# A change to a kernel

A Trainium2 kernel in raw Bass. Each change is traced through the code before it is run; then its result is given, and at the end why.

## The inputs

From the reference program:

~~~python
D_MODEL = 1024
BATCH = 1
SEQ = 1024
DEPTH = 2
CHUNK = 64
HEAD_DIM = 64
MIX_WIDTH = D_MODEL
H_A = 4
BAND_A = 9
REL_CLIP = 128
H_B = 4
KV_B = 2
WINDOW_B = 128
BAND_B = WINDOW_B // CHUNK
H_C = 4
DQK_C = HEAD_DIM // 2
DV_C = HEAD_DIM
H_D = 4
H_IDX = 4
D_IDX = 32
TOPK_MAX = 256
Q_BLOCK = 128
D_FF = 4 * D_MODEL
ROPE_THETA = 10000.0
LN_EPS = 1e-5
DEEPNORM_ALPHA = (2 * DEPTH) ** 0.25
DEEPNORM_BETA = (8 * DEPTH) ** -0.25
IN_SIZES = (
    H_A * HEAD_DIM, H_A * HEAD_DIM, H_A * HEAD_DIM,
    H_B * HEAD_DIM, KV_B * HEAD_DIM, KV_B * HEAD_DIM,
    H_C * 2 * DQK_C, H_C * 2 * DQK_C, H_C * DV_C,
    H_D * HEAD_DIM, HEAD_DIM, HEAD_DIM,
    H_IDX * D_IDX, D_IDX, H_IDX,
)
P_IN = sum(IN_SIZES)
kernel_name = "hybrid_chunk_causal_headgroups"
_drawn_inputs = setup_inputs
def setup_inputs(seed: int = 0) -> dict:
    key = jax.random.key(seed)
    ks = jax.random.split(key, 11)
    f32 = jnp.float32
    return {
        "x": jax.random.normal(ks[0], (BATCH, SEQ, D_MODEL), f32),
        "w_in": jax.random.normal(ks[1], (DEPTH, D_MODEL, P_IN), f32) * D_MODEL ** -0.5,
        "rel_bias": jax.random.normal(ks[2], (DEPTH, H_A, 2 * REL_CLIP + 1), f32) * 0.1,
        "sinks": jax.random.normal(ks[3], (DEPTH, H_B), f32) * 0.5,
        "diff_lambda": jax.random.normal(ks[4], (DEPTH, 4, DQK_C), f32) * 0.1,
        "diff_subln_g": 1.0 + 0.02 * jax.random.normal(ks[5], (DEPTH, DV_C), f32),
        "w_out": jax.random.normal(ks[6], (DEPTH, MIX_WIDTH, D_MODEL), f32) * (MIX_WIDTH ** -0.5 * DEEPNORM_BETA),
        "ln_g": 1.0 + 0.02 * jax.random.normal(ks[7], (DEPTH, 2, D_MODEL), f32),
        "ln_b": 0.02 * jax.random.normal(ks[8], (DEPTH, 2, D_MODEL), f32),
        "w_up": jax.random.normal(ks[9], (DEPTH, D_MODEL, D_FF), f32) * D_MODEL ** -0.5,
        "w_down": jax.random.normal(ks[10], (DEPTH, D_FF, D_MODEL), f32) * (D_FF ** -0.5 * DEEPNORM_BETA),
    }
def setup_inputs(seed=0):
    import zlib
    import numpy as np
    out = dict(_drawn_inputs(seed))
    spreads = {}
    factors = {'rel_bias': 32.944, 'sinks': 8.0, 'diff_lambda': 6.775, 'diff_subln_g': 8.0}
    for name, (base, spread) in spreads.items():
        noise = np.random.default_rng([zlib.crc32(name.encode()), seed]).standard_normal(out[name].shape)
        drawn = base * np.exp(spread * noise) if base else spread * noise
        out[name] = __import__('jax').numpy.asarray(drawn.astype(out[name].dtype))
    for name, factor in factors.items():
        out[name] = (out[name] * factor).astype(out[name].dtype)
    return out
~~~

## The kernel

This version passes the check below. Parts that the changes do not touch are left out, as marked.

~~~python
from contextlib import ExitStack
import numpy as np
import concourse.bass as bass
from concourse import mybir
F32 = mybir.dt.float32
F32R = mybir.dt.float32r
BF16 = mybir.dt.bfloat16
I32 = mybir.dt.int32
U8 = mybir.dt.uint8
ALU = mybir.AluOpType
ACT = mybir.ActivationFunctionType
AX_X = mybir.AxisListType.X
D_MODEL, SEQ, DEPTH, CHUNK, HD = 1024, 1024, 2, 64, 64
P = 128
TILES = SEQ // P
KT = D_MODEL // P
H = 4
D_FF = 4 * D_MODEL
BAND_A, REL_CLIP = 9, 128
TOPK = 256
H_IDX, D_IDX = 4, 32
DQK_C = 32
LN_EPS = 1e-5
ALPHA = (2 * DEPTH) ** 0.25
BIG = 1e30
W = 512
BLK = 256
A_Q, A_K, A_V = 0, 256, 512
B_Q, B_K, B_V = 768, 1024, 1152
C_Q, C_K, C_V = 1280, 1536, 1792
D_Q, D_K, D_V = 2048, 2304, 2368
I_Q, P_IN = 2432, 2596
N_ABC, N_D, N_I = D_Q, I_Q - D_Q, P_IN - I_Q
GROUPS = [(I_Q, P_IN), (D_Q, I_Q)] + [(W * j, W * j + W) for j in (2, 3, 1, 0)]
RING = 4
RAW_RING = 3
BAND_T = 5
A_W = BAND_T * P
B_W = 2 * P
FF_CHUNKS = D_FF // W
FIRST_SEL = TOPK // P
SEL = list(range(FIRST_SEL, TILES))
SEL_N = [P * (i + 1) for i in SEL]
SEL_AT = [sum(SEL_N[:j]) for j in range(len(SEL))]
NSEL = len(SEL)
BY_DVE, BY_ACT = [4, 3, 1], [5, 2, 0]
COL = {j: c for c, j in enumerate(BY_DVE + BY_ACT)}
TAKE_AFTER = {10: 2, 23: 3}
SLAB_OUT = KT * len(GROUPS)
SLAB_UP0 = SLAB_OUT + 2 * 2 * KT
LAST = FF_CHUNKS - 1
N_SLABS = SLAB_UP0 + 2 * KT + 2 * KT * LAST + 2 * KT
def slab_up(c):
    return SLAB_UP0 if c == 0 else SLAB_UP0 + 2 * KT * c
def hidden_place(n):
    c, b = divmod(n, 8)
    half, f = divmod(b, 4) if c == 0 else (b % 2, b // 2)
    return c, f, half
def down_place(n):
    c, b = divmod(n, 16)
    if c < LAST:
        return c, b // 8, b % 8, b % 8
    half, col, t = b // 8, b // 4 % 2, b % 4
    return c, col, 4 * half + t, 4 * col + t
def slab_down(c):
    return SLAB_UP0 + 2 * KT * (c + 1) + (KT if c < LAST else 0)
def turn_bank(n):
    return 2 * (n % 4) + 1 if n >= 40 else n % 4
# ... lines 69 to 81 left out
def _plan_releases():
    used, out, sums = 0, [], {}
    for start, n, name, tail in sorted(slab_runs()):
        assert start == len(out)
        for _ in range(n - len(tail)):
            used += 1
            out.append(("w_used", used))
        for events in tail:
            sums[name] = sums.get(name, 0) + events
            out.append((name, sums[name]))
    assert len(out) == N_SLABS
    return out
RELEASE = _plan_releases()
HEADS = [(kind, h) for kind in "CABD" for h in range(H)]
UNITS = [(hd, i) for hd in range(len(HEADS)) for i in range(TILES)]
S_OF = []
for _hd, _i in UNITS:
    _n = 1 + (S_OF[-1][-1] if S_OF else -1)
    S_OF.append([_n, _n + 1] if HEADS[_hd][0] == "C" else [_n])
UNIT_OF = [u for u, ss in enumerate(S_OF) for _ in ss]
N_UNITS, N_S = len(UNITS), len(UNIT_OF)
PB = 5
C_UNITS = H * TILES
STACK_DMAS = {"C": 12, "A": 5, "B": 5, "D": 5}
STACK_SLAB = SLAB_OUT + RING
def stacked_count(hd):
    return 16 * sum(STACK_DMAS[HEADS[g][0]] for g in range(hd % 2, hd + 1, 2))
def key_tiles(kind, i):
    return range({"A": max(0, i - BAND_T + 1), "B": max(0, i - 1), "C": 0, "D": 0}[kind], i + 1)
def tile_groups(kind, i):
    t = list(key_tiles(kind, i))
    return [t[j:j + 4] for j in range(0, len(t), 4)]
TURNS = []
QK_TURN, P_TURN, P_SLOT = {}, {}, {}
def _plan_turns():
    def qk(p):
        for j in range(4):
            QK_TURN[p, j] = len(TURNS)
            TURNS.append(("qk", p, j))
    qk(0)
    slot = 0
    for u, (hd, i) in enumerate(UNITS):
        for g in range(len(tile_groups(HEADS[hd][0], i))):
            P_TURN[u, g], P_SLOT[u, g] = len(TURNS), slot
            slot += 1
            TURNS.append(("p", u, g))
        if next_pair_after(u):
            qk(hd // 2 + 1)
def next_pair_after(u):
    return u % (2 * TILES) == TILES + 1 and u // (2 * TILES) + 1 < len(HEADS) // 2
_plan_turns()
def n_groups(u):
    return len(tile_groups(HEADS[UNITS[u][0]][0], UNITS[u][1]))
def last_turn(u):
    return P_TURN[u, n_groups(u) - 1]
def last_slot(u):
    return P_SLOT[u, n_groups(u) - 1]
def build(nc, x_in, w_in, bias_in, sinks_in, lam_in, subln_in, w_out, ln_g, ln_b, w_up, w_down,
          ident_in, cs64_in, cs32_in, bmask_in, lam0_in, selc_in, resid, out):
    with ExitStack() as ctx:
        sem_names = """w_hi w_lo w_used t_ready t_hi t_lo p_ready p_out i_rope i_turned i_out
            i_ready i_relu i_acc roped qk_ready p_turned s_ready s_scored s_exp c_mixed pv_group
            o_out mix_done o_ready o_sum x_loaded gb_loaded ln_done u_ready u_relu u_square
            u_hi u_lo d_ready d_sum stored misc_loaded bias_loaded bias_ready chain lam_exp lam_dot
            k_candidate k_counted
            qk_hi qk_lo ik_hi ik_lo i_stacked""".split()
        S = {n: ctx.enter_context(nc.semaphore(n)) for n in sem_names}
        w_loaded = [ctx.enter_context(nc.semaphore(f"w_loaded{j}")) for j in range(RAW_RING)]
        stacked = [ctx.enter_context(nc.semaphore(f"stacked{j}")) for j in range(2)]
        const_loaded = ctx.enter_context(nc.semaphore("const_loaded"))
        x_first = ctx.enter_context(nc.semaphore("x_first"))
        at = [nc.sbuf_base]
        def region(n):
            at[0] = -(-at[0] // 32) * 32
            at[0] += n
            return at[0] - n
        def tensor(name, shape, dtype, offset=None):
            size = int(np.prod(shape[1:])) * mybir.dt.size(dtype)
            return nc.alloc_sbuf_tensor_at(name, [P] + list(shape[1:]), dtype,
                                           offset=region(size) if offset is None else offset)
        X0 = region(4 * SEQ * TILES + 512)
        x = tensor("x", [P, TILES, D_MODEL], F32, X0)
# ... lines 164 to 166 left out
        compared = tensor("compared", [P, 2, SEQ], U8)
        R1 = region(8 * D_MODEL * TILES)
        xhi = tensor("xhi", [P, KT, SEQ], F32R, R1)
        xlo = tensor("xlo", [P, KT, SEQ], F32R, R1 + 4 * KT * SEQ)
        mix = tensor("mix", [P, 4, TILES, W // 2], F32, R1)
        r = R1 + 4 * TILES * D_MODEL
        q_parts = [tensor(f"q_part{j}", [P, SEQ], F32R, r + 4 * SEQ * j) for j in range(2)]
        k_parts = [tensor(f"k_part{j}", [P, SEQ], F32R, r + 4 * SEQ * (2 + j)) for j in range(2)]
# ... lines 175 to 177 left out
        probT = [tensor(f"probT{j}", [P, W], F32, r + 4 * W * j) for j in range(3)]
        probT.append(tensor("probT3", [P, W], F32))
        assert r + 12 * W <= R1 + 8 * D_MODEL * TILES
        R2 = region(4 * TILES * (N_ABC + N_D))
        raw = tensor("raw", [P, N_ABC // BLK, TILES, BLK], F32, R2)
        blk_bytes = 4 * TILES * BLK
        iq_parts = [tensor(f"iq_part{j}", [P, SEQ], F32R, R2 + 4 * SEQ * j) for j in range(2)]
        ik_parts = [tensor(f"ik_part{j}", [P, SEQ], F32R, R2 + 4 * SEQ * (2 + j)) for j in range(2)]
# ... lines 186 to 196 left out
        wlo = [tensor(f"wlo{j}", [P, W], F32R) for j in range(RING)]
        V0 = region(16 * SEQ)
        rot1 = tensor("rot1", [P, SEQ], F32, V0)
        rot2 = tensor("rot2", [P, SEQ], F32, V0 + 4 * SEQ)
        relu_i = [tensor(f"relu_i{j}", [P, SEQ], F32, V0 + 4 * SEQ * (2 + j)) for j in range(2)]
        hidden = [tensor(f"hidden{j}", [P, W], F32, V0 + 4 * W * j) for j in range(4)]
        free_mix = [R1 + 4 * SEQ * j for j in range(4)]
        free_c = [R2 + 5 * blk_bytes + 4 * SEQ * j for j in range(3)]
        free_v = [V0, V0 + 4 * SEQ, V0 + 12 * SEQ, R1 + 3 * blk_bytes]
        stack_c = [[tensor(f"stack_c{s_}{j}", [P, SEQ], F32R, o) for j, o in enumerate(places)]
                   for s_, places in enumerate((free_mix, free_v))]
        stack_64 = [[tensor(f"stack_64{s_}{j}", [P, SEQ], F32R, o) for j, o in enumerate(places)]
                    for s_, places in enumerate((free_c, free_v[:3]))]
        squares = tensor("squares", [P, 4, BLK], F32, R2 + 5 * blk_bytes + 12 * SEQ)
        late1 = tensor("late1", [P, SEQ], F32, R2)
        late2 = tensor("late2", [P, SEQ], F32, R2 + 4 * SEQ)
        prob = [tensor(f"prob{j}", [P, SEQ], F32, X0 + score_bytes + 4 * SEQ * j) for j in range(4)]
        prob.append(tensor("prob4", [P, SEQ], F32, V0 + 8 * SEQ))
        assert score_bytes + 16 * SEQ <= 4 * SEQ * TILES + 512
        signs = tensor("signs", [P, 2, SEQ], BF16, X0 + score_bytes + 8 * SEQ)
        ident = tensor("ident", [P, P], F32)
        cs64 = tensor("cs64", [P, 2, TILES, 32], F32)
        cs32 = tensor("cs32", [P, 2, TILES, 16], F32)
        bmask = tensor("bmask", [P, B_W], F32)
        zero = tensor("zero", [P, 1], F32)
        selc = tensor("selc", [P, 3, NSEL], F32)
        sinks = tensor("sinks", [P, H], F32)
        nsinks = tensor("nsinks", [P, H], F32)
        lam4 = tensor("lam4", [P, 4, DQK_C], F32)
        lam0 = tensor("lam0", [P, 2], F32)
        subln = tensor("subln", [P, DV], F32)
        ldot = tensor("ldot", [P, 2], F32)
        lexp = tensor("lexp", [P, 2], F32)
        ldum = tensor("ldum", [P, DQK_C], F32)
        nlam = tensor("nlam", [P, 1], F32)
        wi = tensor("wi", [P, TILES, H_IDX], F32)
        count = tensor("count", [P, NSEL], F32)
        count2 = tensor("count2", [P, NSEL], F32)
        sgn = tensor("sgn", [P, NSEL], F32)
        rank = tensor("rank", [P, NSEL], F32)
        limit = tensor("limit", [P, NSEL], F32)
        cand2 = tensor("cand2", [P, NSEL], I32)
        cand = tensor("cand", [P, NSEL], I32)
        flip = tensor("flip", [P, NSEL], I32)
        thr = tensor("thr", [P, NSEL], F32)
        nmax = tensor("nmax", [P, 8], F32)
        rsum = tensor("rsum", [P, 8], F32)
        sinkp = tensor("sinkp", [P, 8], F32)
        rinv = tensor("rinv", [P, 2], F32)
        ratio = tensor("ratio", [P, 2], F32)
        bn = tensor("bn", [P, TILES, 2, 6], F32)
        mv = tensor("mv", [P, TILES, 2], F32)
        ms = tensor("ms", [P, 32], F32)
        rs1 = tensor("rs1", [P, 32], F32)
        rs2 = tensor("rs2", [P, 32], F32)
        rsi = tensor("rsi", [P, 32], I32)
        assert at[0] <= nc.sbuf_usable_end, (at[0], nc.sbuf_usable_end)
        ps = ctx.enter_context(nc.psum_tensor("ps", [P, 8, W], F32))
        def block(c0, n, t0=0, nt=TILES):
            return raw[:, c0 // BLK, t0:t0 + nt, c0 % BLK:c0 % BLK + n]
        first = ctx.enter_context(ExitStack())
        blk = first.enter_context(nc.Block())
        @blk.sync
        def _(sp):
            sp.dma_start(x[:], x_in.rearrange("b (t p) d -> p (b t) d", p=P)).then_inc(x_first, 16)
            sp.dma_start(resid, x_in.rearrange("b s d -> (b s) d")).then_inc(x_first, 16)
            sp.dma_start(ident[:], ident_in).then_inc(const_loaded, 16)
            sp.dma_start(cs64[:], cs64_in).then_inc(const_loaded, 16)
            sp.dma_start(cs32[:], cs32_in).then_inc(const_loaded, 16)
            sp.dma_start(bmask[:], bmask_in).then_inc(const_loaded, 16)
            sp.dma_start(selc[:], selc_in).then_inc(const_loaded, 16)
            sp.wait_ge(x_first, 32)
            sp.wait_ge(const_loaded, 80)
        @blk.vector
        def _(dve):
            nc.vector.memset(zero[:], 0.0).then_inc(S["chain"], 1)
            dve.wait_ge(S["chain"], 1)
# ... lines 274 to 280 left out
        def of_layer(a):
            n = len(a.shape)
            names = " ".join("abcdef"[:n])
            return a[bass.ds(layer, 1)].rearrange(f"{names} -> ({names[:3]}) {names[4:]}")
# ... lines 285 to 300 left out
        def _(sp):
            for dst, src in ((sinks[:], sinks_in), (subln[:], subln_in), (lam0[:], lam0_in)):
                sp.dma_start(dst, src[bass.ds(layer, 1)].partition_broadcast(P).rearrange("p a b -> p (a b)")
                             ).then_inc(S["misc_loaded"], 16)
            sp.dma_start(lam4[:], lam_in[bass.ds(layer, 1)].partition_broadcast(P).rearrange(
                "p a b c -> p (a b) c")).then_inc(S["misc_loaded"], 16)
            def stack(hd):
                kind, h = HEADS[hd]
                sp.wait_ge(S["qk_lo"], 4 * (hd // 2 + 1))
                if hd >= 2:
                    sp.wait_ge(S["s_ready"], S_OF[TILES * (hd - 1) - 1][-1] + 1)
                r0 = HD * (h % 2)
                if kind == "C":
# ... lines 314 to 338 left out
        def _(pool):
            for n in range(N_SLABS):
                _, _, a, b = slab_source(n)
                j, w, loaded = n % RING, b - a, wraw[n % RAW_RING][:, 0:b - a]
                pool.wait_ge(w_loaded[n % RAW_RING], 16 * (n // RAW_RING + 1))
                if n >= RING:
                    done, value = RELEASE[n - RING]
                    pool.wait_ge(S[done], value)
                nc.gpsimd.tensor_copy(whi[j][:, 0:w], loaded).then_inc(S["w_hi"], 1)
                pool.wait_ge(S["w_hi"], n + 1)
                nc.gpsimd.tensor_tensor(wlo[j][:, 0:w], loaded, whi[j][:, 0:w].bitcast(F32),
                                        ALU.subtract).then_inc(S["w_lo"], 1)
        @blk.tensor
        def _(pe):
            mm = nc.tensor.matmul
            def turn_stream(cols, base, tiles=range(TILES), before=lambda t: None):
                for t in tiles:
                    for c in range(2):
# ... lines 357 to 366 left out
            def of_x(t, k):
                return x[:, t, P * k:P * k + P]
            def of_mix(t, k):
                return mix[:, k // 2, t, P * (k % 2):P * (k % 2) + P]
# ... lines 371 to 388 left out
            def project(g):
                def free(t):
                    if g == 2:
                        pe.wait_ge(S["i_relu"], NSEL * H_IDX)
                    elif g > 0:
                        pe.wait_ge(S["p_out"], 8 * (g - 1) + t + 1)
                a, b = GROUPS[g]
                product(KT * g, b - a, xhi, xlo, free, S["p_ready"])
# ... lines 397 to 400 left out
            for j in range(4):
                for t in range(4):
                    tt = 4 * (j % 2) + t
                    n = P if j < 2 else D_IDX
                    last = nc.tensor.transpose(ps[0:n, j, P * t:P * t + P],
                                               raw_i[:, tt, P * (j // 2):P * (j // 2) + n], ident[:])
                last.then_inc(S["i_turned"], 1)
            pe.wait_ge(S["i_stacked"], 16 * 3 * (H_IDX + 1))
            for v in range(NSEL * H_IDX):
# ... lines 410 to 413 left out
                for c in range(0, n, W):
                    e = min(n, c + W)
                    last = mm(ps[:, bank + c // W, 0:e - c], iq[h][0:3 * D_IDX, P * i:P * i + P],
                              ik[0:3 * D_IDX, c:e], start=True, stop=True)
# ... lines 418 to 420 left out
            def turn_wait(n):
                if n < 2:
                    return
                what, a, b = TURNS[n - 2]
                if what == "qk":
                    pe.wait_ge(S["qk_lo"], 4 * a + b + 1)
                else:
                    pe.wait_ge(S["p_turned"], P_SLOT[a, b] + 1)
            def turn_qk(p):
                kind, h = HEADS[2 * p]
                q = {"A": A_Q, "B": B_Q, "C": C_Q, "D": 0}[kind] + HD * h
                k = {"A": A_K + HD * h, "B": B_K, "C": C_K + HD * h, "D": D_K - D_Q}[kind]
                for j in range(4):
                    n = QK_TURN[p, j]
                    turn_wait(n)
                    for t in range(4):
                        tt, c = 4 * (j % 2) + t, q if j < 2 else k
                        src = raw_d[:, tt, c:c + P] if kind == "D" else raw[:, c // BLK, tt, c % BLK:c % BLK + P]
                        last = nc.tensor.transpose(ps[:, 4 + n % 2, P * t:P * t + P], src, ident[:])
                    last.then_inc(S["qk_ready"], 1)
            def score(u):
                hd, i = UNITS[u]
# ... lines 443 to 446 left out
                n = P * (i + 1) - k0
                for m, s in enumerate(S_OF[u]):
                    if s >= 2:
                        pe.wait_ge(S["s_scored"], s - 1)
                    for c in range(0, n, W):
                        z = min(n, c + W)
                        o = ps[:, 2 * (s % 2) + c // W, 0:z - c]
                        at_q, at_k = slice(P * i, P * i + P), slice(k0 + c, k0 + z)
                        if kind == "C":
                            q, k = stack_c[hd % 2][2 * m:2 * m + 2]
                            last = mm(o, q[0:3 * DQK_C, at_q], k[0:3 * DQK_C, at_k], start=True, stop=True)
                        else:
                            q, k, k_lo = stack_64[hd % 2]
                            mm(o, q[:, at_q], k[:, at_k], start=True, stop=False)
                            last = mm(o, q[0:HD, at_q], k_lo[0:HD, at_k], start=False, stop=True)
                    last.then_inc(S["s_ready"], 1)
            def turn_p(u, g):
                hd, i = UNITS[u]
                groups = tile_groups(HEADS[hd][0], i)
                turn_wait(P_TURN[u, g])
                for j in range(len(groups[g])):
                    c = P * (4 * g + j)
                    last = nc.tensor.transpose(ps[:, 4 + P_TURN[u, g] % 2, P * j:P * j + P],
                                               prob[S_OF[u][0] % PB][:, c:c + P], ident[:])
                last.then_inc(S["qk_ready"], 1)
            def values(kind, h, kt):
                if kind == "D":
                    return raw_d[:, kt, D_V - D_Q:D_V - D_Q + HD]
                c = {"A": A_V + HD * h, "B": B_V + HD * (h // 2), "C": C_V + HD * h}[kind]
                return raw[:, c // BLK, kt, c % BLK:c % BLK + HD]
            def pv(u, g):
                hd, i = UNITS[u]
                kind, h = HEADS[hd]
                groups = tile_groups(kind, i)
                pe.wait_ge(S["p_turned"], P_SLOT[u, g] + 1)
                if g == 0 and u >= 2:
                    pe.wait_ge(S["o_out"], u - 1)
                for j, kt in enumerate(groups[g]):
                    last = mm(ps[:, 6 + u % 2, 0:HD], probT[P_SLOT[u, g] % 4][:, P * j:P * j + P],
                              values(kind, h, kt), start=(g == 0 and j == 0),
                              stop=(g == len(groups) - 1 and j == len(groups[g]) - 1))
                last.then_inc(S["pv_group"], 1)
# ... lines 489 to 492 left out
            score(1)
            for u in range(N_UNITS + 1):
                if u + 2 < N_UNITS:
                    score(u + 2)
                if u < N_UNITS:
                    if HEADS[UNITS[u][0]][0] == "C":
                        pe.wait_ge(S["c_mixed"], u + 1)
                    else:
                        pe.wait_ge(S["s_exp"], S_OF[u][-1] + 1)
                    for g in range(n_groups(u)):
                        turn_p(u, g)
                if u:
                    for g in range(n_groups(u - 1)):
                        pv(u - 1, g)
                if u < N_UNITS and next_pair_after(u):
                    p = UNITS[u][0] // 2 + 1
                    if HEADS[2 * p][0] in "BD":
# ... lines 510 to 606 left out
        def _(act):
            def split_hi(dst, base, groups=range(16)):
                for n in groups:
                    t, c = divmod(n, 2)
                    act.wait_ge(S["t_ready"], base + n + 1)
                    nc.scalar.activation(dst[:, 4 * c:4 * c + 4, P * t:P * t + P],
                                         ps[:, turn_bank(base + n), :].rearrange("p (j q) -> p j q", j=4),
                                         ACT.Copy).then_inc(S["t_hi"], 1)
            def take_projection(g):
                a, b = GROUPS[g]
                for t in range(TILES):
                    if g < 2:
                        dst, src = (raw_i, raw_d)[g][:, t, 0:b - a], ps[:, t, 0:b - a]
                    else:
                        dst = raw[:, a // BLK:b // BLK, t, :]
                        src = ps[:, t, 0:b - a].rearrange("p (c n) -> p c n", n=BLK)
                    act.wait_ge(S["p_ready"], 8 * g + t + 1)
                    nc.scalar.activation(dst, src, ACT.Copy).then_inc(S["p_out"], 1)
            split_hi(xhi, 0)
            act.wait_ge(S["lam_dot"], 1)
            nc.scalar.activation(lexp[:], ldot[:], ACT.Exp).then_inc(S["lam_exp"], 1)
            take_projection(0)
            take_projection(1)
# ... lines 630 to 634 left out
            for h in range(H_IDX + 1):
                act.wait_ge(S["ik_lo"], 2 if h < H_IDX else 4)
                for j, part in enumerate((0, 1, 0) if h < H_IDX else (0, 0, 1)):
                    dst, src, row = (iq[h], iq_parts[part], D_IDX * h) if h < H_IDX else (ik, ik_parts[part], 0)
                    act.dma_start(dst[D_IDX * j:D_IDX * j + D_IDX, :].bitcast(F32),
                                  src[row:row + D_IDX, :].bitcast(F32)).then_inc(S["i_stacked"], 16)
            for v in range(NSEL * H_IDX):
                n, bank = P * (SEL[v // H_IDX] + 1), 2 * (v % 4)
# ... lines 643 to 648 left out
            for bit in range(31):
                act.wait_ge(S["k_candidate"], bit + 1)
                for m, j in enumerate(BY_ACT):
# ... lines 652 to 654 left out
                    nc.scalar.activation(signs[:, (3 * bit + m) % 2, 0:n],
                                         scores[:, SEL_AT[j]:SEL_AT[j] + n], ACT.Sign,
                                         bias=cand[:, c:c + 1].bitcast(F32),
                                         accum_out=count[:, c:c + 1]).then_inc(S["k_counted"], 1)
                if bit + 1 in TAKE_AFTER:
                    take_projection(TAKE_AFTER[bit + 1])
# ... lines 661 to 664 left out
            def take_turn(n):
                what, a, b = TURNS[n]
                act.wait_ge(S["qk_ready"], n + 1)
                if what == "qk":
                    if b == 0 and a >= 1:
                        for s_ in range(2):
                            act.wait_ge(stacked[s_], stacked_count(2 * a - 2 + s_))
                    dst = (q_parts if b < 2 else k_parts)[0][:, W * (b % 2):W * (b % 2) + W]
                    nc.scalar.activation(dst, ps[:, 4 + n % 2, :], ACT.Copy).then_inc(S["qk_hi"], 1)
                else:
                    hd, i = UNITS[a]
                    w = P * len(tile_groups(HEADS[hd][0], i)[b])
                    slot = P_SLOT[a, b]
                    if slot >= 4:
                        act.wait_ge(S["pv_group"], slot - 3)
                    nc.scalar.activation(probT[slot % 4][:, 0:w], ps[:, 4 + n % 2, 0:w], ACT.Copy
                                         ).then_inc(S["p_turned"], 1)
            def exponent(u):
                hd, i = UNITS[u]
                kind, h = HEADS[hd]
                n = P * len(key_tiles(kind, i))
                for s in S_OF[u]:
                    act.wait_ge(S["s_scored"], s + 1)
                    b = prob[s % PB][:, 0:n]
                    last = nc.scalar.activation(b, b, ACT.Exp, bias=nmax[:, s % 8:s % 8 + 1], scale=-1.0,
                                                accum_out=rsum[:, s % 8:s % 8 + 1])
                    if kind == "B":
                        last = nc.scalar.activation(sinkp[:, s % 8:s % 8 + 1], sinks[:, h:h + 1], ACT.Exp,
                                                    bias=nmax[:, s % 8:s % 8 + 1])
                    last.then_inc(S["s_exp"], 1)
            for j in range(4):
                take_turn(QK_TURN[0, j])
            exponent(0)
            exponent(1)
            for u in range(N_UNITS):
                for g in range(n_groups(u)):
                    take_turn(P_TURN[u, g])
                if next_pair_after(u):
                    for j in range(4):
                        take_turn(QK_TURN[UNITS[u][0] // 2 + 1, j])
                if u + 2 < N_UNITS:
                    exponent(u + 2)
            def load_norm(j):
                for dst, src in ((gain, ln_g), (shift, ln_b)):
                    act.dma_start(dst[:], of_layer(src)[j:j + 1, :].partition_broadcast(P).rearrange(
                        "p a d -> p (a d)")).then_inc(S["gb_loaded"], 16)
            act.wait_ge(S["mix_done"], 1)
# ... lines 712 to 715 left out
            def relu(n):
                act.wait_ge(S["u_ready"], n + 1)
                if n >= 4:
                    act.wait_ge(S["u_lo"], n - 3)
                _, f, half = hidden_place(n)
                nc.scalar.activation(hidden[n % 4][:], ps[:, 2 * f + half, :], ACT.Relu).then_inc(S["u_relu"], 1)
            def hidden_hi(n):
                c, f, half = hidden_place(n)
                act.wait_ge(S["u_square"], n + 1)
                nc.scalar.activation(hhi[c % 2][:, f, W * half:W * half + W], hidden[n % 4][:],
                                     ACT.Copy).then_inc(S["u_hi"], 1)
            def take_hidden(first, n):
                for m in range(first, first + n):
                    relu(m)
                    if m > first:
                        hidden_hi(m - 1)
                hidden_hi(first + n - 1)
# ... lines 733 to 744 left out
        def _(dve):
            v_ = nc.vector
            steps = [0]
            def then(ins):
                steps[0] += 1
                ins.then_inc(S["chain"], 1)
                dve.wait_ge(S["chain"], steps[0])
            def then_next_but_one(ins):
                steps[0] += 1
                ins.then_inc(S["chain"], 1)
                dve.wait_ge(S["chain"], steps[0] - 1)
            def rsqrt(v, n, a, b, ib):
                then(v_.tensor_scalar(ib[:, 0:n], v.bitcast(I32), 1, None, ALU.arith_shift_right))
                then(v_.tensor_scalar(a.bitcast(I32), ib[:, 0:n], -1.0, 1597463007.0, ALU.mult, ALU.add))
                for _ in range(4):
                    then(v_.tensor_tensor(b, a, a, ALU.mult))
                    then(v_.tensor_tensor(b, b, v, ALU.mult))
                    then(v_.tensor_scalar(b, b, -0.5, 1.5, ALU.mult, ALU.add))
                    then(v_.tensor_tensor(a, a, b, ALU.mult))
            def split_lo(dst, hi, base, groups=range(16)):
                for n in groups:
                    t, c = divmod(n, 2)
                    dve.wait_ge(S["t_hi"], base + n + 1)
                    at_ = (slice(None), slice(4 * c, 4 * c + 4), slice(P * t, P * t + P))
                    v_.tensor_tensor(dst[at_], ps[:, turn_bank(base + n), :].rearrange("p (j q) -> p j q", j=4),
                                     hi[at_].bitcast(F32), ALU.subtract).then_inc(S["t_lo"], 1)
# ... lines 771 to 788 left out
            then(v_.tensor_scalar(subln[:], subln[:], lam0[:, 1:2], None, ALU.mult))
            v_.tensor_scalar(nsinks[:], sinks[:], -1.0, None, ALU.mult).then_inc(S["lam_dot"], 1)
            split_lo(xlo, xhi, 0)
            dve.wait_ge(S["lam_exp"], 1)
# ... lines 793 to 821 left out
            def seg(j):
                return scores[:, SEL_AT[j]:SEL_AT[j] + SEL_N[j]]
            def compare(j, threshold, op, total):
                c = COL[j]
                return v_.tensor_scalar(compared[:, c % 2, 0:SEL_N[j]], seg(j), threshold, 0.0, op,
                                        ALU.add, accum_out=total[:, c:c + 1])
            for j in COL:
                then_next_but_one(compare(j, 0.0, ALU.is_ge, count))
            dve.wait_ge(S["chain"], steps[0])
            then(v_.tensor_scalar(sgn[:], count[:], float(TOPK), None, ALU.is_ge))
            then(v_.tensor_tensor(rank[:], sgn[:], selc[:, 0, :], ALU.mult))
            then(v_.tensor_tensor(rank[:], rank[:], selc[:, 1, :], ALU.add))
            v_.tensor_copy(limit[:, 0:3], rank[:, 0:3])
            then(v_.scalar_tensor_tensor(out=limit[:, 3:6], in0=rank[:, 3:6], scalar=2.0,
                                         in1=selc[:, 2, 3:6], op0=ALU.mult, op1=ALU.subtract))
            then(v_.tensor_scalar(sgn[:], sgn[:], 2.0, -1.0, ALU.mult, ALU.add))
            for j in COL:
                ins = v_.tensor_scalar(seg(j), seg(j), sgn[:, COL[j]:COL[j] + 1], None, ALU.mult)
            v_.memset(cand[:, 0:3], 1 << 30)
            v_.memset(cand[:, 3:6], (1 << 30) - (1 << 31)).then_inc(S["k_candidate"], 1)
            dve.wait_ge(S["k_candidate"], 1)
            for bit in range(30, -1, -1):
                for j in BY_DVE:
                    then_next_but_one(compare(j, cand[:, COL[j]:COL[j] + 1].bitcast(F32), ALU.is_ge, count))
                v_.tensor_scalar(cand2[:], cand[:], (1 << bit) >> 1, None, ALU.bitwise_xor)
                dve.wait_ge(S["chain"], steps[0])
                dve.wait_ge(S["k_counted"], 3 * (31 - bit))
# ... lines 849 to 852 left out
                dve.wait_ge(S["k_candidate"], 32 - bit)
            then(v_.tensor_scalar(cand[:, 3:6], cand[:, 3:6], 0x7FFFFFFF, None, ALU.bitwise_and))
            then(v_.memset(flip[:], 1))
            then(v_.tensor_tensor(cand2[:, 3:6], cand[:, 3:6], flip[:, 3:6], ALU.add))
            for j in BY_ACT:
                then_next_but_one(compare(j, cand2[:, COL[j]:COL[j] + 1].bitcast(F32), ALU.is_ge, count))
            dve.wait_ge(S["chain"], steps[0])
            then(v_.tensor_tensor(flip[:, 3:6], count[:, 3:6], rank[:, 3:6], ALU.is_ge))
            then(v_.tensor_tensor(cand[:, 3:6], cand[:, 3:6], flip[:, 3:6], ALU.add))
            then(v_.tensor_tensor(thr[:], cand[:].bitcast(F32), sgn[:], ALU.mult))
            for j in COL:
                ins = v_.tensor_scalar(seg(j), seg(j), sgn[:, COL[j]:COL[j] + 1], None, ALU.mult)
            then(ins)
            dve.wait_ge(S["p_out"], 8 * 4)
# ... lines 867 to 869 left out
            def above():
                for j in COL:
                    then(compare(j, thr[:, COL[j]:COL[j] + 1], ALU.is_gt, count2))
                then(v_.tensor_scalar(count2[:], count2[:], -1.0, float(TOPK), ALU.mult, ALU.add))
            def select(j):
                n, c = SEL_N[j], COL[j]
                eq, run = late1[:, 0:n], late2[:, 0:n]
                then(v_.tensor_scalar(eq, seg(j), thr[:, c:c + 1], None, ALU.is_equal))
                then(v_.tensor_tensor_scan(run, eq, eq, 0.0, ALU.add, ALU.max))
                then(v_.scalar_tensor_tensor(out=eq, in0=run, scalar=count2[:, c:c + 1], in1=eq,
                                             op0=ALU.is_le, op1=ALU.mult))
                then(v_.scalar_tensor_tensor(out=eq, in0=seg(j), scalar=thr[:, c:c + 1], in1=eq,
                                             op0=ALU.is_gt, op1=ALU.add))
                then(v_.tensor_scalar(seg(j), eq, -1.0, BIG, ALU.add, ALU.mult))
            def scale_bias(h):
                then(v_.tensor_scalar(bias_a[:, h], bias_a[:, h], HD ** 0.5, None, ALU.mult))
                v_.memset(bias_a[0:CHUNK, h, A_W - CHUNK:A_W], -BIG)
                then(v_.memset(bias_a[CHUNK:P, h, 0:CHUNK], -BIG))
            def weigh(u):
                hd, i = UNITS[u]
                kind, h = HEADS[hd]
                n = P * len(key_tiles(kind, i))
                for s in S_OF[u]:
                    dve.wait_ge(S["s_ready"], s + 1)
                    if s >= PB:
                        dve.wait_ge(S["qk_ready"], last_turn(UNIT_OF[s - PB]) + 1)
                    src = ps[:, 2 * (s % 2):2 * (s % 2) + 2, :].rearrange("p b n -> p (b n)")
                    if kind == "C" or (kind == "D" and i < FIRST_SEL):
                        then(v_.memset(src[0:CHUNK, n - CHUNK:n], -BIG))
                        add = zero[:, 0:1].broadcast_to((P, n))
                    elif kind == "A":
                        add = bias_a[:, h, A_W - n:A_W]
                    elif kind == "B":
                        add = bmask[:, B_W - n:B_W]
                    else:
                        add = seg(i - FIRST_SEL)
                    v_.tensor_tensor_reduce(
                        out=prob[s % PB][:, 0:n], in0=src[:, 0:n], in1=add,
                        scale=-((DQK_C if kind == "C" else HD) ** -0.5),
                        scalar=nsinks[:, h:h + 1] if kind == "B" else 3e38,
                        op0=ALU.add, op1=ALU.min, accum_out=nmax[:, s % 8:s % 8 + 1]
                    ).then_inc(S["s_scored"], 1)
            def mix_maps(u):
                _, i = UNITS[u]
                n = P * (i + 1)
                s0, s1 = S_OF[u]
                dve.wait_ge(S["s_exp"], s1 + 1)
                then(v_.reciprocal(ratio[:, 0:1], rsum[:, s1 % 8:s1 % 8 + 1]))
                then(v_.tensor_scalar(ratio[:, 1:2], ratio[:, 0:1], rsum[:, s0 % 8:s0 % 8 + 1], nlam[:, 0:1],
                                      ALU.mult, ALU.mult))
                p0, p1 = prob[s0 % PB][:, 0:n], prob[s1 % PB][:, 0:n]
                v_.scalar_tensor_tensor(out=p0, in0=p1, scalar=ratio[:, 1:2], in1=p0,
                                        op0=ALU.mult, op1=ALU.add).then_inc(S["c_mixed"], 1)
            def take_output(u):
                hd, i = UNITS[u]
                kind, h = HEADS[hd]
                s = S_OF[u][0] % 8
                dve.wait_ge(S["s_exp"], S_OF[u][-1] + 1)
                if kind == "B":
                    then(v_.tensor_tensor(rsum[:, s:s + 1], rsum[:, s:s + 1], sinkp[:, s:s + 1], ALU.add))
                then(v_.reciprocal(rinv[:, u % 2:u % 2 + 1], rsum[:, s:s + 1]))
                dve.wait_ge(S["pv_group"], last_slot(u) + 1)
                v_.tensor_scalar(mix[:, "ABCD".index(kind), i, HD * h:HD * h + HD], ps[:, 6 + u % 2, 0:HD], rinv[:, u % 2:u % 2 + 1],
                                 None, ALU.mult).then_inc(S["o_out"], 1)
            def square_c(t0):
                o = mix[:, 2, t0:t0 + 4, :]
                then(v_.tensor_tensor(squares[:], o, o, ALU.mult))
                then(v_.tensor_reduce(ms[:, 4 * t0:4 * t0 + 16].rearrange("p (t h) -> p t h", t=4),
                                      squares[:].rearrange("p t (h d) -> p t h d", d=HD), AX_X, ALU.add))
            def norm_c(t0):
                o = mix[:, 2, t0:t0 + 4, :].rearrange("p t (h d) -> p t h d", d=HD)
                shape = (P, 4, H, HD)
                sc = rs1[:, 4 * t0:4 * t0 + 16].rearrange("p (t h) -> p t h", t=4).unsqueeze(3)
                then(v_.tensor_tensor(o, o, sc.broadcast_to(shape), ALU.mult))
                then(v_.tensor_tensor(o, o, subln[:].unsqueeze(1).unsqueeze(1).broadcast_to(shape), ALU.mult))
            def split_pair(p):
                for j in range(4):
                    at_ = (slice(None), slice(W * (j % 2), W * (j % 2) + W))
                    hi, lo = q_parts if j < 2 else k_parts
                    dve.wait_ge(S["qk_hi"], 4 * p + j + 1)
                    v_.tensor_tensor(lo[at_], ps[:, 4 + QK_TURN[p, j] % 2, :], hi[at_].bitcast(F32),
                                     ALU.subtract).then_inc(S["qk_lo"], 1)
            def between(u):
                hd, i = UNITS[u]
                if hd == 2 and i < H:
                    if i == 0:
                        dve.wait_ge(S["bias_loaded"], 16)
                    scale_bias(i)
                if hd == 4:
                    if i == 1:
                        dve.wait_ge(S["o_out"], C_UNITS)
                    if i in (1, 2):
                        square_c(4 * (i - 1))
                    if i == 3:
                        then(v_.tensor_scalar(ms[:], ms[:], 1.0 / HD, LN_EPS, ALU.mult, ALU.add))
                        rsqrt(ms[:], 32, rs1[:], rs2[:], rsi)
                    if i in (4, 5):
                        norm_c(4 * (i - 4))
                if hd == 6 and i in (1, 2):
                    rope(block(B_Q, BLK, 4 * (i - 1), 4), 4, cs64, 32, 4 * (i - 1), 4, (late1, late2))
                if hd == 6 and i in (3, 4):
                    rope(block(B_K, P, 4 * (i - 3), 4), 2, cs64, 32, 4 * (i - 3), 4, (late1, late2))
                if hd == 6 and i == 4:
                    v_.memset(flip[:], 0).then_inc(S["roped"], 1)
                if hd == 7 and i in (3, 5):
                    t0 = 2 * (i - 3)
                    rope(raw_d[:, t0:t0 + 4, 0:5 * HD], 5, cs64, 32, t0, 4, (late1, late2))
                if hd == 7 and i == 5:
                    v_.memset(flip[:], 0).then_inc(S["roped"], 1)
                if hd == 8 and i == 1:
                    above()
                if hd in (9, 10, 11) and i in (0, 4):
                    select(2 * (hd - 9) + i // 4)
            split_pair(0)
            weigh(0)
            weigh(1)
            mix_maps(0)
            for u in range(N_UNITS):
                if u + 1 < C_UNITS:
                    mix_maps(u + 1)
                if u + 2 < N_UNITS:
                    weigh(u + 2)
                if u:
                    take_output(u - 1)
                if next_pair_after(u):
                    split_pair(UNITS[u][0] // 2 + 1)
                between(u)
            take_output(N_UNITS - 1)
            dve.wait_ge(S["o_out"], N_UNITS)
            v_.memset(flip[:], 0).then_inc(S["mix_done"], 1)
            split_lo(mlo, mhi, 16)
            dve.wait_ge(S["x_loaded"], 16)
            def sum_out(half):
                for n in range(8 * half, 8 * half + 8):
                    g, t = n // 4 % 2, 4 * half + n % 4
                    dve.wait_ge(S["o_ready"], n + 1)
                    xs = x[:, t, W * g:W * g + W]
                    v_.scalar_tensor_tensor(out=xs, in0=xs, scalar=ALPHA, in1=ps[:, n % 8, :],
                                            op0=ALU.mult, op1=ALU.add).then_inc(S["o_sum"], 1)
                dve.wait_ge(S["o_sum"], 8 * half + 8)
            def norm(t0):
                for t in range(t0, t0 + 4):
                    for j in range(2):
                        ins = v_.bn_stats(bn[:, t, j, :], x[:, t, W * j:W * j + W])
                then(ins)
                for t in range(t0, t0 + 4):
                    ins = v_.bn_aggr(mv[:, t, :], bn[:, t, :, :])
                then(ins)
                then(v_.tensor_scalar(ms[:, 0:4], mv[:, t0:t0 + 4, 1], LN_EPS, None, ALU.add))
                rsqrt(ms[:, 0:4], 4, rs1[:, 0:4], rs2[:, 0:4], rsi)
                for t in range(t0, t0 + 4):
# ... lines 1021 to 1023 left out
                    then(v_.tensor_tensor(xs, xs, gain[:], ALU.mult))
                    v_.tensor_tensor(xs, xs, shift[:], ALU.add).then_inc(S["ln_done"], 1)
            sum_out(0)
            dve.wait_ge(S["gb_loaded"], 32)
# ... lines 1028 to 1032 left out
            def square(n):
                dve.wait_ge(S["u_relu"], n + 1)
                v_.tensor_tensor(hidden[n % 4][:], hidden[n % 4][:], hidden[n % 4][:], ALU.mult
                                 ).then_inc(S["u_square"], 1)
            def hidden_lo(n):
                c, f, half = hidden_place(n)
                at_ = (slice(None), f, slice(W * half, W * half + W))
                dve.wait_ge(S["u_hi"], n + 1)
                v_.tensor_tensor(hlo[c % 2][at_], hidden[n % 4][:], hhi[c % 2][at_].bitcast(F32),
                                 ALU.subtract).then_inc(S["u_lo"], 1)
            def take_hidden(first, n):
                for m in range(first, first + n):
                    square(m)
                    if m > first:
                        hidden_lo(m - 1)
                hidden_lo(first + n - 1)
            def sum_down(first, count_):
                for n in range(first, first + count_):
                    c, col, t, bank = down_place(n)
                    dve.wait_ge(S["d_ready"], n + 1)
                    xs = x[:, t, W * col:W * col + W]
                    if c == 0:
                        ins = v_.scalar_tensor_tensor(out=xs, in0=xs, scalar=ALPHA, in1=ps[:, bank, :],
                                                      op0=ALU.mult, op1=ALU.add)
                    else:
                        ins = v_.tensor_tensor(xs, xs, ps[:, bank, :], ALU.add)
                    ins.then_inc(S["d_sum"], 1)
            take_hidden(0, 4)
# ... lines 1061 to 1073 left out
DV = HD
def constants():
    def cs(dim):
        inv = np.float32(10000.0) ** (-np.arange(0, dim, 2, dtype=np.float32) / np.float32(dim))
        ang = (np.arange(SEQ, dtype=np.float32)[:, None] * inv[None, :].astype(np.float32)).astype(np.float32)
        both = np.stack([np.cos(ang), np.sin(ang)]).astype(np.float32)
        return np.ascontiguousarray(both.reshape(2, TILES, P, dim // 2).transpose(2, 0, 1, 3))
# ... lines 1081 to 1093 left out
def kernel(x, w_in, rel_bias, sinks, diff_lambda, diff_subln_g, w_out, ln_g, ln_b, w_up, w_down):
# ... lines 1095 to 1108 left out
    aps = [nc.dram_tensor(n, a.shape, mybir.dt.from_np(a.dtype), kind="ExternalInput").ap()
           for n, a in arrays.items()]
    resid = nc.dram_tensor("resid", (SEQ, D_MODEL), F32).ap()
    out = nc.dram_tensor("out_x", (1, SEQ, D_MODEL), F32, kind="ExternalOutput").ap()
# ... lines 1113 to 1116 left out
~~~

## The check

Each version is built for the chip and then run in the instruction-level simulator with its race detector on. The run must end, and the outputs must be finite and agree with the reference within bounds. A version can fail by a data race, a semaphore race, a deadlock, NaN or inf, wrong values, a read of memory that it has not written, or a refusal by the build. The simulator fills memory that was never written with NaN and refuses most reads of bytes that still belong to an earlier tile. The race detector takes semaphore waits and drains, with what follows from them, as order. Queue order serves between TensorE's matmuls and transposes, except in the row-tile case below; on another engine it does not order a compute instruction's write after an earlier compute instruction's read, whatever the distance. It also counts as data races, when nothing orders them, two engines on one PSUM bank and 32-partition quadrant, reads included; two matmuls from different row tiles of one tiling mode into one bank and quadrant; and two Pool instructions in which different Q7 cores both read or both write the same 16 partitions, the cores being counted from each operand's start partition. A wait on an engine's compute instruction covers its earlier compute instructions. Most reads of SBUF or PSUM bytes last written under another tensor's name are refused, padding included.

## Change 1, to the kernel above

~~~diff
--- before.py
+++ after.py
@@ -100,8 +100,9 @@
     S_OF.append([_n, _n + 1] if HEADS[_hd][0] == "C" else [_n])
 UNIT_OF = [u for u, ss in enumerate(S_OF) for _ in ss]
 N_UNITS, N_S = len(UNITS), len(UNIT_OF)
-PB = 5
 C_UNITS = H * TILES
+PROB_OF = [s % 6 if UNIT_OF[s] < C_UNITS else s % 5 for s in range(N_S)]
+BEFORE = [max([r for r in range(s) if PROB_OF[r] == PROB_OF[s]], default=None) for s in range(N_S)]
 STACK_DMAS = {"C": 12, "A": 5, "B": 5, "D": 5}
 STACK_SLAB = SLAB_OUT + RING
 def stacked_count(hd):
@@ -212,6 +213,7 @@
         late2 = tensor("late2", [P, SEQ], F32, R2 + 4 * SEQ)
         prob = [tensor(f"prob{j}", [P, SEQ], F32, X0 + score_bytes + 4 * SEQ * j) for j in range(4)]
         prob.append(tensor("prob4", [P, SEQ], F32, V0 + 8 * SEQ))
+        prob.append(tensor("prob5", [P, SEQ], F32, R1 + 3 * blk_bytes + 4 * SEQ))
         assert score_bytes + 16 * SEQ <= 4 * SEQ * TILES + 512
         signs = tensor("signs", [P, 2, SEQ], BF16, X0 + score_bytes + 8 * SEQ)
         ident = tensor("ident", [P, P], F32)
@@ -467,7 +469,7 @@
                 for j in range(len(groups[g])):
                     c = P * (4 * g + j)
                     last = nc.tensor.transpose(ps[:, 4 + P_TURN[u, g] % 2, P * j:P * j + P],
-                                               prob[S_OF[u][0] % PB][:, c:c + P], ident[:])
+                                               prob[PROB_OF[S_OF[u][0]]][:, c:c + P], ident[:])
                 last.then_inc(S["qk_ready"], 1)
             def values(kind, h, kt):
                 if kind == "D":
@@ -685,7 +687,7 @@
                 n = P * len(key_tiles(kind, i))
                 for s in S_OF[u]:
                     act.wait_ge(S["s_scored"], s + 1)
-                    b = prob[s % PB][:, 0:n]
+                    b = prob[PROB_OF[s]][:, 0:n]
                     last = nc.scalar.activation(b, b, ACT.Exp, bias=nmax[:, s % 8:s % 8 + 1], scale=-1.0,
                                                 accum_out=rsum[:, s % 8:s % 8 + 1])
                     if kind == "B":
@@ -891,8 +893,8 @@
                 n = P * len(key_tiles(kind, i))
                 for s in S_OF[u]:
                     dve.wait_ge(S["s_ready"], s + 1)
-                    if s >= PB:
-                        dve.wait_ge(S["qk_ready"], last_turn(UNIT_OF[s - PB]) + 1)
+                    if BEFORE[s] is not None:
+                        dve.wait_ge(S["qk_ready"], last_turn(UNIT_OF[BEFORE[s]]) + 1)
                     src = ps[:, 2 * (s % 2):2 * (s % 2) + 2, :].rearrange("p b n -> p (b n)")
                     if kind == "C" or (kind == "D" and i < FIRST_SEL):
                         then(v_.memset(src[0:CHUNK, n - CHUNK:n], -BIG))
@@ -904,7 +906,7 @@
                     else:
                         add = seg(i - FIRST_SEL)
                     v_.tensor_tensor_reduce(
-                        out=prob[s % PB][:, 0:n], in0=src[:, 0:n], in1=add,
+                        out=prob[PROB_OF[s]][:, 0:n], in0=src[:, 0:n], in1=add,
                         scale=-((DQK_C if kind == "C" else HD) ** -0.5),
                         scalar=nsinks[:, h:h + 1] if kind == "B" else 3e38,
                         op0=ALU.add, op1=ALU.min, accum_out=nmax[:, s % 8:s % 8 + 1]
@@ -917,7 +919,7 @@
                 then(v_.reciprocal(ratio[:, 0:1], rsum[:, s1 % 8:s1 % 8 + 1]))
                 then(v_.tensor_scalar(ratio[:, 1:2], ratio[:, 0:1], rsum[:, s0 % 8:s0 % 8 + 1], nlam[:, 0:1],
                                       ALU.mult, ALU.mult))
-                p0, p1 = prob[s0 % PB][:, 0:n], prob[s1 % PB][:, 0:n]
+                p0, p1 = prob[PROB_OF[s0]][:, 0:n], prob[PROB_OF[s1]][:, 0:n]
                 v_.scalar_tensor_tensor(out=p0, in0=p1, scalar=ratio[:, 1:2], in1=p0,
                                         op0=ALU.mult, op1=ALU.add).then_inc(S["c_mixed"], 1)
             def take_output(u):
@@ -985,15 +987,16 @@
             weigh(1)
             mix_maps(0)
             for u in range(N_UNITS):
+                if u + 2 < N_UNITS:
+                    weigh(u + 2)
                 if u + 1 < C_UNITS:
                     mix_maps(u + 1)
-                if u + 2 < N_UNITS:
-                    weigh(u + 2)
-                if u:
-                    take_output(u - 1)
+                if u >= 2:
+                    take_output(u - 2)
                 if next_pair_after(u):
                     split_pair(UNITS[u][0] // 2 + 1)
                 between(u)
+            take_output(N_UNITS - 2)
             take_output(N_UNITS - 1)
             dve.wait_ge(S["o_out"], N_UNITS)
             v_.memset(flip[:], 0).then_inc(S["mix_done"], 1)
~~~

### Trace

1. The hunks in diff order.
   - `PB` is replaced by `PROB_OF` (s % 6 in C units, s % 5 later) and `BEFORE` (latest earlier map in the same slot).
   - A sixth buffer, `prob5`, is placed at R1 + 3*blk_bytes + 4*SEQ.
   - `turn_p`, `exponent`, `weigh` and `mix_maps` index `prob` by `PROB_OF`. The reuse wait in `weigh` uses `BEFORE`.
   - The DVE loop now runs `weigh(u + 2)` before `mix_maps(u + 1)`, and `take_output(u - 2)` replaces `take_output(u - 1)`. A `take_output(N_UNITS - 2)` is added at the tail. This touches `o_out`, PSUM banks 6 and 7, `rsum`, `nmax` and `rinv`.

2. Place of `prob5`. blk_bytes = 4*8*256 = 8192, so the buffer covers R1+28672 to R1+32768. That is `mix[:, 3]`, tiles 4 to 7. `free_mix` ends at R1+16384, `mix[:, 2]` spans R1+16384 to R1+24576, and `free_v[3]` spans R1+24576 to R1+28672. The probT region begins at or after r = R1+32768. No buffer live during C units overlaps, and nothing is added to the SBUF total.

3. Older contents at those bytes. `xhi` covers them. Its PE readers precede the `s_ready` increments that `weigh` awaits, and a wait on an engine's compute instruction covers its earlier compute instructions. `prob5` is first written by `weigh` at s = 5, under its own name, before Exp reads it. D outputs land there only from unit 100, long after the last slot-5 map, s = 59. The waits of `take_output` on `pv_group` cover those older PE reads. This place is closed.

4. `BEFORE` at the seam. C maps are s = 0..63. s = 64 takes slot 4, last used by 58 (unit 29). s = 65 takes slot 0 after 60, 66 slot 1 after 61, 67 slot 2 after 62, and 68 slot 3 after 63. For s = 6, `BEFORE` is 0. The wait is on `last_turn` of that unit. A C turn has waited on `c_mixed`, so both maps of the unit are finished with, the second one included. The probability buffers themselves are ordered.

5. Does the new order deadlock? In DVE trip u of the C part, `weigh(u + 2)` handles s = 2u+4 and 2u+5 and needs turns of unit u-1. Those need `mix_maps(u - 1)`, done in trip u-2. `score(u + 2)` on PE follows trip u-1, whose `pv(u - 2)` needs `o_out` >= u-3, supplied by `take_output(u - 4)` in DVE trip u-2. Its turns also need ACT, whose `exponent(u)` needs only `weigh(u)`. For u = 2, weigh(4) needs the turn of unit 1, `mix_maps(1)` ran in trip 0, and no `o_out` is needed yet. The later kinds have `BEFORE` = s-5, an older unit. No cycle appears.

6. Trip 9 and the pair turns. `split_pair(1)` needs `qk_hi`, which needs PE to pass `pv(8)`. That needs `o_out` >= 7, given by `take_output(6)` in trip 8. At u = 33 `between` waits for `o_out` >= 32, and `take_output(31)` is issued just above it in that trip. Neither place hangs.

7. PSUM output banks. `take_output(u - 2)` reads bank 6 + u%2. `pv(u)` writes that bank only after `o_out` >= u-1, which that read increments. `pv(u - 1)` uses the other bank. `rinv` alternates by unit parity, with chain waits between reuses. Both stand.

8. The statistics rings have 8 columns. Can `nmax[s % 8]` be overwritten too early? Before it writes s = 2u+4, `weigh(u + 2)` has waited for the turn of unit u-1, which implies that ACT finished the exponents of unit u-2 (s-8). That column is safe.

9. Can `rsum[s % 8]` be overwritten before `take_output` reads it? In the C part `take_output(u - 2)` reads column S_OF[u-2][0] % 8 = (2u-4) % 8 through `v_.reciprocal(rinv..., rsum[:, s:s + 1])`. `exponent(u + 2)` writes column (2u+4) % 8 through `accum_out=rsum[:, s % 8:s % 8 + 1]`. The two columns are equal.

10. Numbers for u = 2. `take_output(0)` reads `rsum[:, 0:1]`. `exponent(4)` writes it for s = 8, after `act.wait_ge(S["s_scored"], 9)`. The ninth increment comes from `weigh(4)`, which DVE trip 2 now issues first. Then come `mix_maps(3)`, with its own wait on `s_exp` >= 8, and only then `take_output(0)`. In the old order `take_output(0)` ran in trip 1, before `weigh(4)` in trip 2, so the increment covered the read.

11. Could another chain order ACT after that read? ACT trip 2 takes the turn of unit 2, which has one group. It waits on `qk_ready`, so on `turn_p(2)` and `c_mixed` >= 3, given by `mix_maps(2)` in DVE trip 1. Its slot is 2, so there is no `pv_group` wait. PE trips 0 to 2 reach at most `pv(1)`, which has no `o_out` wait. The first PE wait for `take_output(0)` is `pv(2)`, in PE trip 3. `take_output(0)` waits on `s_exp` >= 2, which only says that the first value exists. Nothing orders the ACT write after the DVE read.

12. A middle trip, u = 16: `take_output(14)` reads column 28 % 8 = 4. `exponent(18)` writes s = 36, column 4, after `s_scored` >= 37 from `weigh(18)`, earlier in that DVE trip. The `pv_group` waits in ACT trip 16 reach back at most to unit 14 or 15, and those products need `o_out` for unit 13 at most. The pair stays open. In the last such trip, u = 29, `take_output(27)` reads column 54 % 8 = 6 and `exponent(31)` writes s = 62, column 6. One-map kinds advance one column per unit, so 8 columns suffice there.

13. Weighing. The `rsum` overlap is present in every C trip from u = 2, with no wait to make it order on any schedule. An early overwrite would also give a wrong divisor, but the detector should report the unordered read and write first. The forecast is a data race between ACT's Exp accumulator and DVE's reciprocal on `rsum`.

Verdict before the run: it fails with a data race (chance of passing: 3 in 100).

### Result

The version failed with a data race.

~~~text
RaceCondition: Single-core race (core 0)
READ(rsum_153) without proper synchronization with prior op WRITE(rsum_153) which is Activation instruction #218, but this READ is only synchronized with Activation instructions through #216.
Prior Instruction I-10815 : ACT Activation wait:S[s_scored]>=9 out=[dt.float32@prob2_122_set:[[1024, 128], [1, 640]], dt.float32@rsum_153_set:[[8, 128], [1, 1]]] in=[dt.float32@prob2_122_set:[[1024, 128], [1, 640]], dt.float32@nmax_152_set:[[8, 128], [1, 1]], -1, 0] func=ActivationFunctionType.Exp  update:S[s_exp]++1
Current Instruction I-12862 : DVE Reciprocal wait:S[s_exp]>=2 out=[dt.float32@rinv_155_set:[[2, 128], [1, 1]]] in=[dt.float32@rsum_153_set:[[8, 128], [1, 1]]]  update:S[chain]++1
~~~

## Trying a fix

Steps 9 to 11 found it: `exponent(4)` (I-10815, `s_scored` >= 9) overwrites `rsum[:, 0:1]` beside the reciprocal of `take_output(0)` (I-12862, `s_exp` >= 2). The read must precede `weigh(u + 2)`; that also covers trip 30, columns 56 and 64.

~~~diff
--- before.py
+++ after.py
@@ -988,10 +988,10 @@
             mix_maps(0)
             for u in range(N_UNITS):
+                if u >= 2:
+                    take_output(u - 2)
                 if u + 2 < N_UNITS:
                     weigh(u + 2)
                 if u + 1 < C_UNITS:
                     mix_maps(u + 1)
-                if u >= 2:
-                    take_output(u - 2)
                 if next_pair_after(u):
                     split_pair(UNITS[u][0] // 2 + 1)
~~~

The reciprocal now comes before the `s_scored` increment that admits the overwrite by `exponent(u + 2)`. Weighing still precedes mixing, and no memory is added. The new risk is a cycle: `take_output(u - 2)` needs `pv(u - 2)` in PE trip u-1, whose scores and `c_mixed` come from earlier DVE trips, so none appears. At u = 33 `take_output(31)` still precedes the `o_out` wait. A hidden fault at a left-out line is the remaining risk. Chance of passing: 92 in 100.

The patched version passed the check.

The run confirms the order and shows no deadlock or second fault; the patched version was not run on a chip. It cures the race. It gives up delaying the output past `weigh`: the `pv_group` wait of unit u-2 again precedes `weigh(u + 2)`. Hoisting only the reciprocal would keep that delay, so with eight columns and no added wait "must precede" holds for the read alone. It is too strict as a general rule: more columns, or a wait that holds the `exponent` write until after the read, would also order the pair. The added wait was not run. In "columns 56 and 64" the numbers are maps; both use column 0.

## Why change 1 failed

The code gives the rule, and both runs agree: with eight columns, a column's last read comes before the increment that releases its next writer, unless another wait orders that writer. Before the change, `take_output(u - 2)` stood in trip u-1, ahead of `weigh(u + 2)`. A chip could divide by another unit's sum: the Trainium skill's architecture page says engines run in parallel and synchronize only through semaphores. That was not run.

The trace in hindsight. Steps 9 to 11 decided it, and step 10 gives the reported pair exactly.

Step 5 is false in "needs only `weigh(u)`": on ACT, `exponent(u)` also stands behind the turns of unit u-2 and their `pv_group` waits. Its "`BEFORE` = s-5" for the later kinds is also false for s = 64, whose `BEFORE` is 58, as step 4 has it; this does not make a cycle.

Step 12 is false in "In the last such trip, u = 29". In trip 30 `take_output(28)` reads 56 % 8 = 0 and `exponent(32)` writes 64 % 8 = 0, after `weigh(32)` earlier in that trip.

Step 13 is false in "present in every C trip from u = 2". Trips 9 and 25 are ordered, because the later `turn_qk` turns wait on `qk_lo` from `split_pair`, issued after `take_output`. Trip 31 reads column 2, next written for s = 66, released in trip 32.

The pass of the patched version settles the doubts about `prob5` and the seam for the checker. It also shows no deadlock, though with `take_output` at the head of the trip.

To carry over. When a software pipeline delays a consumer or issues a producer earlier, recount every small ring indexed by the same counter, here `rsum` with two maps per unit, and check that the last read precedes the increment that releases the slot's next writer, or that another wait orders that writer after the read.
